# A change to a kernel

A Trainium2 kernel in raw Bass. Each change is traced through the code before it is run; then its result is given, and at the end why.

## The inputs

From the reference program:

~~~python
D_MODEL = 1024
BATCH = 1
SEQ = 512
DEPTH = 2
CHUNK = 64
MIX_WIDTH = D_MODEL
ATT_HEADS = 8
ATT_HEAD_DIM = 64
ATT_WIDTH = ATT_HEADS * ATT_HEAD_DIM
LEFT_CHUNKS = 8
BAND = (LEFT_CHUNKS + 1) * CHUNK
REL_CLIP = 256
RET_HEADS = 4
RET_HEAD_DIM = 128
RET_WIDTH = RET_HEADS * RET_HEAD_DIM
SPLIT_WIDTHS = (ATT_WIDTH, ATT_WIDTH, ATT_WIDTH, ATT_WIDTH,
                RET_WIDTH, RET_WIDTH, RET_WIDTH, RET_WIDTH)
IN_WIDTH = sum(SPLIT_WIDTHS)
EPS = 1e-6
ROPE_BASE = 10000.0
NEG_INF = -1e30
DEPTH_2 = 1
D_MIX = D_MODEL
N_MIXERS = 4
GROUP_W = D_MIX // N_MIXERS
HEAD_DIM = 64
N_HEADS_GROUP = GROUP_W // HEAD_DIM
QK_SCALE = HEAD_DIM ** -0.5
POOL_WINDOWS = (2, 4, 8, 16)
POOL_CH = GROUP_W // len(POOL_WINDOWS)
MAX_WINDOW = 16
RWKV_DECAY_LORA = 64
RWKV_A_LORA = 64
RWKV_GATE_LORA = 128
RWKV_COLS = 3 * GROUP_W + RWKV_DECAY_LORA + RWKV_A_LORA + RWKV_GATE_LORA
RWKV_GN_EPS = 64e-5
GLA_GATE_LORA = 16
GLA_GATE_TAU = 16.0
GLA_COLS = 4 * GROUP_W + GLA_GATE_LORA
def setup_inputs(seed=0):
    out = dict(first_inputs(seed))
    for name, value in second_inputs(seed + 1).items():
        if name != "x":
            out[name + "_2"] = value
    return out
def setup_inputs(seed=0):
    import zlib
    import numpy as np
    out = dict(_drawn_inputs(seed))
    spreads = {}
    factors = {'rel_bias': 6.771,
     'pool_b_2': 8.0,
     'rwkv_w2_2': 2.879,
     'rwkv_k_k_2': 15.825,
     'rwkv_ln_w_2': 2.683,
     'rwkv_ln_b_2': 29.314}
    for name, (base, spread) in spreads.items():
        noise = np.random.default_rng([zlib.crc32(name.encode()), seed]).standard_normal(out[name].shape)
        drawn = base * np.exp(spread * noise) if base else spread * noise
        out[name] = __import__('jax').numpy.asarray(drawn.astype(out[name].dtype))
    for name, factor in factors.items():
        out[name] = (out[name] * factor).astype(out[name].dtype)
    return out
~~~

## The kernel

This version passes the check below. Parts that the changes do not touch are left out, as marked.

~~~python
import itertools
import math
from contextlib import ExitStack
import concourse.bass as bass
import numpy as np
from concourse import mybir
F32 = mybir.dt.float32
F32R = mybir.dt.float32r
I32 = mybir.dt.int32
ALU = mybir.AluOpType
ACT = mybir.ActivationFunctionType
AX_X = mybir.AxisListType.X
P = 128
SEQ = 512
D = 1024
KT = D // P
TT = SEQ // P
CHUNK = 64
CLIP = 256
ATT_HEADS, ATT_DIM = 8, 64
# ... lines 21 to 25 left out
FT = D_FF // P
G = 256
UNIT = 1024
RAW = 4
SPLIT = 3
BANKS = 8
LEVELS = (64, 32, 16, 8, 4, 2, 1)
ORDER = (32, 16, 8, 4, 2, 1, 64, 128, 256)
# ... lines 34 to 37 left out
FFN_NORM, MIX_NORM, LAST_NORM = (2, 4), 3, 6
MID_NORM = FFN_NORM[0]
GAINS = ("gain0", "gain1", "final norm_ffn1", "norm_mix", "norm_ffn2", "final_gain", "norm_final")
NEXT_NORM = {0: 1, 1: MID_NORM, 2: MIX_NORM, 3: 4, 4: LAST_NORM}
# ... lines 42 to 48 stand in the diff
FILL_STEPS = (2, 1, 1, 1) * 4
OUT_STEPS = ((0, 1, 0), (0, 1, 1), (1, 1, 0), (0, 0, 0), (0, 0, 1), (1, 1, 1), (1, 0, 0), (1, 0, 1))
# ... lines 51 to 75 left out
        self.sems, self.count, self.at, self.bank = {}, {}, {}, {}
# ... lines 77 to 80 left out
            self.sems[name] = self.ctx.enter_context(self.nc.semaphore(name.replace(" ", "_")))
# ... lines 82 to 85 left out
    def of(self, name, *key):
        if self.known is None:
            return self.sem(name), 1
        name, value = self.known[(name, *key)]
        return self.sem(name), value
class Engine:
    def __init__(self, e, signals):
        self.e, self.signals, self.last, self.seen = e, signals, None, {}
    def up(self, name, *key, by=1):
        s, sem = self.signals, SHARED_BY.get(name, name)
        s.count[sem] = s.count.get(sem, 0) + by
        s.at[(name, *key)] = self.last = (sem, s.count[sem])
        return s.sem(sem), by
    def mark(self, name, *key):
        if self.last:
            self.signals.at[(name, *key)] = self.last
    def before(self):
        return self.signals.sem(self.last[0]), self.last[1]
    def wait_ge(self, sem, value):
        if value > self.seen.get(sem.name, 0):
            self.seen[sem.name] = value
            self.e.wait_ge(sem, value)
def unit_order(t):
    order = []
# ... lines 110 to 123 left out
    order += mixer_tiles(0, 1)
    order += mixer_tiles(10, 12, 11, 13) + mixer_group(0)
    order += mixer_tiles(14, 16, 15, 17) + [t["w_mix_ga"]]
# ... lines 127 to 133 stand in the diff
        self.nc, self.names, self.at, self.end = nc, names, -(-at // 32) * 32, end
    def room(self, name, *shape, dt=F32):
        self.names[name] = self.names.get(name, 0) + 1
        size = -(-int(np.prod(shape)) * 4 // 32) * 32
        assert self.at + size <= self.end, (name, self.at + size, self.end)
        h = self.nc.alloc_sbuf_tensor_at(f"sb_{name}_{self.names[name]}", [P, *shape], dt, offset=self.at)
        self.at += size
        return h[(slice(None),) * (1 + len(shape))]
class Memory:
    def __init__(self, nc, ctx):
        names = {}
        region = lambda at, end: Region(nc, names, at, end)
        stay = region(nc.sbuf_base, nc.sbuf_usable_end // 32 * 32)
        end = stay.end
# ... lines 148 to 169 left out
        self.banks = [ctx.enter_context(nc.psum_tensor(f"bank{i}", [P, 512], F32)) for i in range(BANKS)]
# ... lines 171 to 205 left out
        m.gate, m.up = r.room("gate", 2, SEQ), r.room("up", 2, SEQ)
        return m
    def mixers(self, region, rotary_at, xg_at, phase_at, end):
        m = self.mix = Stage()
        r = region(phase_at, end)
        m.mixer = r.room("mixer", N_MIXER)
        m.rows = r.room("rows", 2, G)
# ... lines 213 to 221 stand in the diff
            kq, c2 = r.room(f"kq_{name}", 2, 2, SEQ), r.room(f"c_{name}", 2, SEQ)
            k2, q2 = kq[:, 0], kq[:, 1]
# ... lines 224 to 243 left out
        m.tokA, m.tokB = r.room("tokA", TT, 512), r.room("tokB", TT, 512)
# ... lines 245 to 255 left out
        r = region(factors_at, kept_at)
        m.X, m.XT, m.AT = (r.room(n, 4, TT * P) for n in ("X", "XT", "AT"))
        at_AT = r.at - 4 * 4 * TT * P
# ... lines 259 to 265 stand in the diff
        m.U = flat(m.kkE).rearrange("p (a b) -> p a b", b=G)
    def columns(self, name):
        at, n = COLS[name]
        return self.cols[:, at:at + n]
    def col(self, name, i, rows=slice(0, P)):
        if name == GAINS[MID_NORM]:
            return self.mid_gain[:, i:i + 1]
        at = COLS[name][0] + i
        return self.cols[rows, at:at + 1]
    def table(self, name):
        at, n = MIXER[name]
# ... lines 277 to 287 left out
def tiles(ap):
    return ap.rearrange("p (a b) -> p a b", b=P)
# ... lines 290 to 295 left out
    at = slice(m, 2 * m) if right else slice(0, m)
# ... lines 297 to 306 left out
def blk(i):
    return slice(i * P, (i + 1) * P)
# ... lines 309 to 315 left out
def tensor_engine(e, s, mem, units):
    p, of, bank = Engine(e, s), s.of, s.bank
    banks, x = mem.banks, mem.x
    emptied, held, turn, used = [None] * BANKS, set(), [0], [0]
    def take(key, freed_by):
        i = turn[0] % BANKS
        while i in held:
            turn[0] += 1
            i = turn[0] % BANKS
        turn[0] += 1
        if emptied[i]:
            p.wait_ge(*of(*emptied[i]))
        bank[key], emptied[i] = i, freed_by
        return i
    def group(out, pairs, *signal):
        for n, (lhsT, rhs) in enumerate(pairs):
            made = e.matmul(out, lhsT, rhs, start=n == 0, stop=n == len(pairs) - 1)
        if signal:
            made.then_inc(*p.up(*signal))
    def transposes(i, blocks, *signal):
        for n, in_ in enumerate(blocks):
            made = e.transpose(banks[i][:, blk(n)], in_, mem.ident)
        made.then_inc(*p.up(*signal))
    def next_unit():
        n = used[0]
        used[0] += 1
        p.wait_ge(*of("weights split", n))
        width, slot = units[n].shape[-1], n % SPLIT
        return n, mem.w_high[:, slot, 0:width], mem.w_low[:, slot, 0:width]
    def three_passes(out, w, v, first, last):
        e.matmul(out, w[0], v[0], start=first, stop=False)
        e.matmul(out, w[0], v[1], start=False, stop=False)
        return e.matmul(out, w[1], v[0], start=False, stop=last)
    def feature_major(key, freed_by, n_units, k_tiles, rhs, made):
        i, k = take(key, freed_by), 0
        held.add(i)
        for _ in range(n_units):
            n, high, low = next_unit()
            for j in range(high.shape[-1] // P):
                if made(k):
                    p.wait_ge(*of(*made(k)))
                last = three_passes(banks[i][:, :], (high[:, blk(j)], low[:, blk(j)]), rhs(k), k == 0,
# ... lines 358 to 362 left out
    def feature_steps(key, freed_by, k_tiles, rhs, made):
        i = take(key, freed_by)
        held.add(i)
        n, high, low = next_unit()
        for k in range(k_tiles):
            p.wait_ge(*of(*made(k)))
            last = three_passes(banks[i][:, :], (high[:, blk(k)], low[:, blk(k)]), rhs(k), k == 0, k == k_tiles - 1)
# ... lines 370 to 376 left out
    def token_major(name, key, pieces, norm):
# ... lines 378 to 380 left out
        for u in range(KT // 2):
            n, high, low = next_unit()
            step = 0
            for j in range(2):
                k, c = 2 * u + j, slice(j * 512, (j + 1) * 512)
                for t, i in enumerate(out):
                    a = (mem.xg_high[:, k, blk(t)], mem.xg_low[:, k, blk(t)])
                    last = three_passes(banks[i][:, :], a, (high[:, c], low[:, c]), k == 0, k == KT - 1)
# ... lines 389 to 448 left out
        for _ in token_major("rv", n, 1, n):
# ... lines 450 to 475 left out
        for _ in beside:
# ... lines 477 to 542 left out
        for _ in filling:
# ... lines 544 to 570 left out
        order = [(what, f) for f in range(FT) for what in ("gate", "up")]
# ... lines 572 to 583 left out
    def mixers():
# ... lines 585 to 597 left out
        def linear_attention(name, fill):
# ... lines 599 to 606 left out
            def scores(n):
                size, x2 = ORDER[n], m.E2[n % 2]
                p.wait_ge(*of("factors", name, n))
                if size <= 64:
                    two = [take(("pairs", name, n, k), ("pairs taken", name, n, k)) for k in range(2)]
                    for g in range(2):
                        for t in range(TT):
                            for k, i in enumerate(two):
                                et, at = x2[64 * k:64 * k + 64, g, blk(t)], g * G + t * 64
                                made = e.matmul(banks[i][:, at:at + 64].rearrange("p (n c) -> p n c", c=size), et,
# ... lines 617 to 637 left out
            last = len(ORDER) - 1
            for half in range(2):
                i = take(("mixed", name, half), ("mixed landed", name, half))
                p.wait_ge(*of("near done", name))
                p.wait_ge(*of("far", name, last, 3))
# ... lines 643 to 659 left out
        def gla_steps():
# ... lines 661 to 666 left out
            for f in range(2):
                i = take(("gla gate", f), ("gla sized", f))
                p.wait_ge(*of("gla a landed"))
# ... lines 670 to 682 left out
        def rwkv_steps():
            for f in range(8):
                projected("rwkv", f, "rwkv landed", f)
                yield
        def operand_steps():
            yield
            for f in range(2):
                for what, r in (("sigma", slice(0, 64)), ("a gate", slice(64, 128))):
                    i = take((what, f), (what, f))
                    p.wait_ge(*of("rwkv tanh"))
# ... lines 693 to 700 left out
            for half in range(2):
                i = take(("gate out", half), ("g tok", half))
                p.wait_ge(*of("rwkv sigmoid"))
# ... lines 704 to 715 left out
            for t in range(TT):
                for f in range(2):
                    at = 4 * t + 2 * f
# ... lines 719 to 725 stand in the diff
                next(projections)
            elif n < 3:
                next(values_g)
                next(projections)
            elif n < 6:
                next(projections)
                if n > 3:
                    next(projections, None)
# ... lines 734 to 741 stand in the diff
        inverse(m)
        p.mark("TensorE at", "recurrence")
        recurrence(m)
    def inverse(m):
# ... lines 746 to 768 left out
        def side_products():
            for h in HEADS:
# ... lines 771 to 774 left out
                p.wait_ge(*of("tokB", TT - 1))
# ... lines 776 to 782 left out
        for size in (2, 4, 8, 16, 32):
            half_of = lambda ap, right, size=size: lambda t: halves(ap[:, blk(t)], size, right)
            compact = lambda b, t, size=size: b[:, t * 64:(t + 1) * 64].rearrange("p (n c) -> p n c", c=size)
            def product(h):
                p.wait_ge(*of("below", size, h))
                p.wait_ge(*of("X made", size, h))
                per_tile(("Pm product", size, h), ("Pm", size, h), tile_of(m.CT[:, h % 2, :]), tile_of(m.X[:, h, :]),
                         whole)
            def updates(h):
                p.wait_ge(*of("Pm", size, h))
                p.wait_ge(*of("XT made", size, h))
# ... lines 794 to 808 left out
        for _ in side:
            pass
        for h in HEADS:
            p.wait_ge(*of("Gv", h))
            p.wait_ge(*of("XT made", 64, h))
            per_tile(("W1 product", h), ("W1", h), tile_of(m.XT[:, h, :]),
                     lambda t: m.Gv[:, h, t * 64:(t + 1) * 64], cols64)
            r = slice(64 * (h % 2), 64 * (h % 2) + 64)
# ... lines 817 to 843 stand in the diff
        for c in range(n_chunks):
            t, r = c // 2, slice(64 * (c % 2), 64 * (c % 2) + 64)
            i = take(("carried", c), ("U", c))
# ... lines 847 to 851 left out
            if c % 2 == 0:
                o = take(("rwkv out", t), ("rwkv out landed", t))
                held.add(o)
            for f in range(2):
# ... lines 856 to 862 stand in the diff
                for f in range(2):
                    lo, hi = blk(f), slice(G + f * P, G + (f + 1) * P)
                    group(banks[i][:, lo], [(m.tokA[r, t, hi], m.tokB[r, t, hi]),
                                            (m.tokB[r, t, lo], m.U[r, t, lo])], "S step", c)
            if c % 2 == 1:
                p.wait_ge(*of("U", c))
                p.wait_ge(*of("M_rb", 3))
                for h in HEADS:
# ... lines 871 to 873 left out
                    made = e.matmul(banks[o][:, o_cols], m.M_rb[:, h, blk(t)], m.U[:, t, o_cols], start=False,
                                    stop=True, skip_group_check=True)
                made.then_inc(*p.up("rwkv out", t))
# ... lines 877 to 901 stand in the diff
        transposes(i, [m.y_tok["rwkv"][:, t, blk(f)] for f in range(2)], "turned y", "rwkv", t)
    p.wait_ge(*of("ones"))
# ... lines 904 to 910 left out
def vector_engine(e, s, mem, units):
    v, of, x = Engine(e, s), s.of, mem.x
    done, used = [0], [0]
    def bank(*key):
        return mem.banks[s.bank[key]]
    def tt(out, a, b, op, *signal):
        v.wait_ge(*v.before())
        e.tensor_tensor(out, a, b, op).then_inc(*v.up(*signal))
# ... lines 919 to 921 left out
    def stt(out, a, scalar, b, op0, op1, *signal):
        v.wait_ge(*v.before())
        e.scalar_tensor_tensor(out=out, in0=a, scalar=scalar, in1=b, op0=op0, op1=op1).then_inc(*v.up(*signal))
# ... lines 925 to 927 left out
    def reduce(out, in_, *signal):
        v.wait_ge(*v.before())
        e.tensor_reduce(out, in_, AX_X, ALU.add).then_inc(*v.up(*signal))
    def scan(out, data, *signal):
        v.wait_ge(*v.before())
        e.tensor_tensor_scan(out, mem.table("restart"), data, 0.0, ALU.mult, ALU.add).then_inc(*v.up(*signal))
# ... lines 934 to 938 left out
    def fence(*key):
        v.mark("VectorE at", *key)
        for name in ("TensorE at", "ScalarE at", "GpSimdE at"):
            if s.known and (name, *key) in s.known:
                v.wait_ge(*of(name, *key))
    def split_through(end):
        while done[0] < min(end, len(units)):
# ... lines 946 to 948 left out
            v.wait_ge(*of("weights high", n))
            tt(mem.w_low[:, slot, 0:width], mem.raw[:, n % RAW, 0:width],
               mem.w_high[:, slot, 0:width].bitcast(F32), ALU.subtract, "weights split", n)
    def use(n=1):
        for _ in range(n):
            split_through(used[0] + SPLIT)
            used[0] += 1
    def xg_low(norm, f):
        v.wait_ge(*of("xg high", norm, f))
# ... lines 958 to 1000 left out
    def layers_normed(f):
        v.wait_ge(*of("mid ready"))
        stt(x[:, f, :], x[:, f, :], mem.col("final_gain", f), mem.inv_mid, ALU.mult, ALU.mult, *STEP)
# ... lines 1004 to 1009 stand in the diff
        if NEXT_NORM[n] != LAST_NORM:
# ... lines 1011 to 1028 left out
        for part in (part1, part2, part3):
            stt(m.angle, m.turns, -part, m.angle, ALU.mult, ALU.add, *STEP)
        ts(m.angle, m.angle, math.pi * (1 - 1e-7), -math.pi * (1 - 1e-7), ALU.min, ALU.max, "angle")
    def layer(n):
# ... lines 1033 to 1069 left out
        for _ in product("rv", 1):
# ... lines 1071 to 1087 left out
        for _ in beside:
# ... lines 1089 to 1097 left out
        def turn_output(t):
            part = (slice(None), slice(None), blk(t))
# ... lines 1100 to 1102 left out
        def filler():
# ... lines 1104 to 1150 left out
        for _ in filling:
# ... lines 1152 to 1166 left out
        last = len(OUT_STEPS) - 1
# ... lines 1168 to 1194 left out
    def mixers():
# ... lines 1196 to 1281 left out
        q2, k2, c2, _ = m.operands["hgrn"]
        low = m.E2[0]
        for f in range(2):
# ... lines 1285 to 1291 left out
            v.wait_ge(*of("hgrn sigmoid", f))
# ... lines 1293 to 1297 left out
        v.wait_ge(*of("hgrn logs"))
        tt(c2, c2, low, ALU.add, *STEP)
        def gla_steps():
            q2, k2, c2, v2 = m.operands["gla"]
            for f in range(2):
                use()
                v.wait_ge(*of("gla q", f))
# ... lines 1305 to 1307 left out
                v.wait_ge(*of("gla k", f))
# ... lines 1309 to 1311 left out
            v.wait_ge(*of("gla a", 0))
            tt(m.ga[0:16, :], bank("gla a", 0)[0:16, :], mem.inv_rms[0:16, :], ALU.mult, "gla a landed")
            for f in range(2):
                v.wait_ge(*of("gla gate", f))
                ts(c2[:, f, :], bank("gla gate", f)[:, :], mem.col("gla_b", f), 0.0, ALU.add, ALU.min, "gla low", f)
            yield
            v.wait_ge(*of("gla logs"))
            tt(flat(c2), flat(c2), flat(v2[:, 0:2, :]), ALU.subtract, *STEP)
            yield
        values_h, others, values_g = value_steps("hgrn"), gla_steps(), value_steps("gla")
# ... lines 1322 to 1332 left out
        def rwkv_steps():
            for f in range(8):
                shifted = m.shifted[:, f % 2, :]
                use()
                v.wait_ge(*of("rwkv", f))
                if f >= 2:
                    v.wait_ge(*of("rwkv own", f - 2))
                tt(shifted, bank("rwkv", f)[:, :], mem.inv_rms, ALU.mult, "rwkv landed", f)
                v.wait_ge(*of("rwkv own", f))
                stt(m.mixed[:, f, 1:], shifted[:, 0:SEQ - 1], mem.col("rwkv_mu", f), m.mixed[:, f, 1:],
                    ALU.mult, ALU.add, "rwkv mixed", f)
                yield
        rr, rk, kk, eI = m.mixed[:, 0:2, :], m.mixed[:, 2:4, :], m.bI, m.rE
        def operand_steps():
            yield
            norms = small[:, 176:192]
            v.wait_ge(*of("key norm"))
            ts(norms, bank("key norm")[:, 0:16], 1e-24, None, ALU.max, ALU.bypass, "key floored")
            yield
            v.wait_ge(*of("sigma", 1))
            for f in range(2):
                scan(m.cum[:, f, :], m.sigma[:, f, :], "sigma summed", f)
            tt(m.tmp, m.cum, m.sigma, ALU.subtract, "sigma before")
            for f in range(2):
                v.wait_ge(*of("key turned", f))
                stt(kk[:, f, :], rk[:, f, :], mem.col("rwkv_k_k", f), bank("key turned", f)[:, :], ALU.mult, ALU.mult,
                    "key scaled", f)
            yield
            v.wait_ge(*of("a gate", 1))
            v.wait_ge(*of("rwkv exps"))
            tt(m.kkE, kk, m.tmp, ALU.mult, *STEP)
            tt(m.bI, kk, m.a_gate, ALU.mult, *STEP)
            stt(m.bI, m.bI, -1.0, eI, ALU.mult, ALU.mult, *STEP)
            yield
            for f in range(2):
                ts(m.tmp[:, f, :], m.a_gate[:, f, :], 1.0, mem.col("rwkv_k_a", f), ALU.subtract, ALU.mult, *STEP)
                stt(rk[:, f, :], m.tmp[:, f, :], 1.0, rk[:, f, :], ALU.add, ALU.mult, *STEP)
                stt(m.sigma[:, f, :], rr[:, f, :], mem.col("rwkv_r_k", f), rk[:, f, :], ALU.mult, ALU.mult, *STEP)
            yield
# ... lines 1372 to 1378 stand in the diff
                finish_hgrn()
                next(projections)
            elif n < 3:
                next(values_g)
                next(projections)
            elif n < 6:
                next(projections)
# ... lines 1386 to 1393 stand in the diff
        recurrence(m)
    def inverse(m, finish_gla):
        fence("inverse")
# ... lines 1397 to 1399 left out
        def first_pairs(what, ap, h, mask, *signal):
            v.wait_ge(*of(what + " product", h))
            v.wait_ge(*v.before())
            e.copy_predicated(tiles(ap), over_tiles(mask).bitcast(I32), tiles(bank(what, h)[:, :])).then_inc(*v.up(*signal))
# ... lines 1404 to 1421 left out
        for size in (2, 4, 8, 16, 32):
            def update(what, ap, right, h):
                part = halves(ap, size, right)
# ... lines 1425 to 1434 left out
        for _ in side:
            pass
        for h in HEADS:
            r = slice(64 * (h % 2), 64 * (h % 2) + 64)
            v.wait_ge(*of("W2T product", h))
            ts(m.W2T[r, :, h // 2, :], tiles(bank("W2T product", h)[r, :]), 1.0, None, ALU.mult, ALU.bypass, "W2T", h)
    def recurrence(m):
        fence("recurrence")
# ... lines 1443 to 1460 stand in the diff
            per_head = lambda ap: ap.unsqueeze(2).to_broadcast([P, 4, 64])
            v.wait_ge(*of("rwkv out landed", t))
# ... lines 1463 to 1468 left out
            v.wait_ge(*of("rwkv root", t))
            recip(var, var, *STEP)
            tt(heads(out), heads(out), per_head(var), ALU.mult, *STEP)
            v.wait_ge(*of("gate ready"))
# ... lines 1473 to 1479 stand in the diff
        n_chunks = SEQ // CHUNK
        for c in range(n_chunks):
            t, r = c // 2, slice(64 * (c % 2), 64 * (c % 2) + 64)
# ... lines 1483 to 1489 stand in the diff
                v.wait_ge(*of("faded", c))
# ... lines 1491 to 1493 left out
            if c % 2 == 1:
                for _ in finishing:
                    pass
                finishing = finish_tile(t)
# ... lines 1498 to 1505 stand in the diff
            pass
        for f in range(KT):
            if f % 4 == 0:
                use()
            v.wait_ge(*of("mix last", f))
# ... lines 1511 to 1529 left out
def scalar_engine(e, s, mem, units, t):
    a, of, x = Engine(e, s), s.of, mem.x
    done, used = [0], [0]
    def bank(*key):
        return mem.banks[s.bank[key]]
    def act(out, in_, *signal, func=ACT.Identity, scale=1.0, bias=0.0, accum=None):
        if a.last:
            a.wait_ge(*a.before())
        e.activation(out, in_, func, bias=bias, scale=scale, accum_out=accum).then_inc(*a.up(*signal))
    STEP = ("ScalarE step",)
    def fence(*key):
        a.mark("ScalarE at", *key)
        for name in ("TensorE at", "VectorE at", "GpSimdE at"):
            if s.known and (name, *key) in s.known:
                a.wait_ge(*of(name, *key))
    def split_through(end):
        while done[0] < min(end, len(units)):
# ... lines 1547 to 1549 left out
            a.wait_ge(s.loads(f"weights {n % RAW}"), 16 * (n // RAW + 1))
            if n >= SPLIT:
                a.wait_ge(*of("weights used", n - SPLIT))
            act(mem.w_high[:, n % SPLIT, 0:width], mem.raw[:, n % RAW, 0:width], "weights high", n)
    def use(n=1):
        for _ in range(n):
            split_through(used[0] + SPLIT)
            used[0] += 1
    def x_made(norm, f):
        if norm == 0:
            a.wait_ge(s.loads(f"x load {f}"), 16)
        else:
            a.wait_ge(*of("out added", BEFORE_NORM[norm], f))
# ... lines 1563 to 1570 left out
        before = TIME_BEFORE.get(norm)
# ... lines 1572 to 1605 left out
    def added(n, f):
# ... lines 1607 to 1619 left out
    def layer(n):
# ... lines 1621 to 1627 left out
        def product(name, pieces):
            for u in range(KT // 2):
                use()
                for piece in range(pieces):
                    if u == KT // 2 - 1 and piece == pieces - 1:
                        for i in range(TT):
                            if landed(name, i) == name + " landed by S":
                                a.wait_ge(*of(name, n))
                                a.wait_ge(*of("rms side", n))
                                act(m.tok[name][:, i, :], bank(name, n, i)[:, :], landed(name, i), n, i,
                                    scale=mem.inv_rms_t[:, i:i + 1],
                                    func=ACT.Silu if name == "rg" else ACT.Identity)
                    yield
        for _ in product("rv", 1):
# ... lines 1642 to 1658 left out
        for _ in beside:
# ... lines 1660 to 1718 left out
        for _ in filling:
# ... lines 1720 to 1728 left out
        last = len(OUT_STEPS) - 1
# ... lines 1730 to 1749 left out
    def mixers():
# ... lines 1751 to 1754 left out
        def linear_attention(name, fill):
            q2, k2, c2, v2 = m.operands[name]
            fill(0)
            def factor(n):
# ... lines 1759 to 1761 left out
                scale = 1.0 if name == "hgrn" else 1.0 / 16
# ... lines 1763 to 1797 left out
        def value_steps(name):
            for u in range(KT // 2):
                use()
                if u == KT // 2 - 1:
                    a.wait_ge(*of("v", name))
                    for i in range(TT):
                        act(m.operands[name][3][:, i, :], bank("v", name, i)[:, :], "v landed by S", name, i,
                            scale=mem.inv_rms_t[:, i:i + 1])
# ... lines 1806 to 1809 left out
        q2, k2, c2, _ = m.operands["hgrn"]
        low = m.E2[0]
        for f in range(2):
            use()
            a.wait_ge(*of("hgrn q landed", f))
            act(q2[:, f, :], q2[:, f, :], "hgrn silu", f, func=ACT.Silu)
            use()
            a.wait_ge(*of("hgrn k landed", f))
# ... lines 1818 to 1822 left out
        def gla_steps():
# ... lines 1824 to 1830 left out
            for f in range(2):
                a.wait_ge(*of("gla low", f))
# ... lines 1833 to 1838 left out
        values_h, others, values_g = value_steps("hgrn"), gla_steps(), value_steps("gla")
        def fill_hgrn(n):
            if n == 0:
# ... lines 1842 to 1844 left out
                for f in range(2):
                    for r in (slice(0, 64), slice(64, 128)):
                        a.wait_ge(*of("pool out", f, r.start))
                        act(m.y_pool[r, f, :], bank("pool out", f, r.start)[r, :], "y pool", f, r.start,
                            scale=mem.col("pool_scale", f, r), bias=small[r, 168 + f:169 + f])
# ... lines 1850 to 1856 left out
        def rwkv_steps():
            for f in range(8):
                use()
                a.wait_ge(*of("rwkv landed", f))
                a.wait_ge(*of("kept"))
                act(m.mixed[:, f, :], m.shifted[:, f % 2, :], "rwkv own", f, scale=small[:, 100 + f:101 + f])
                yield
        def operand_steps():
            a.wait_ge(*of("rwkv mixed", 7))
            act(m.mixed[0:64, 6, :], m.mixed[0:64, 6, :], "rwkv tanh", func=ACT.Tanh)
            act(m.mixed[:, 7, :], m.mixed[:, 7, :], "rwkv sigmoid", func=ACT.Sigmoid)
            a.wait_ge(*of("xg read", MIX_NORM))
            for f in range(2):
                act(m.kI[:, f, :], m.mixed[:, 2 + f, :], "key squares", func=ACT.Square, scale=mem.col("rwkv_k_k", f))
            yield
            for f in range(2):
                for what, out, bias in (("sigma", m.sigma, "rwkv_w0"), ("a gate", m.a_gate, "rwkv_a0")):
                    a.wait_ge(*of(what + " in", f))
                    act(out[:, f, :], bank(what, f)[:, :], what, f, func=ACT.Sigmoid, bias=mem.col(bias, f))
            a.wait_ge(*of("key norm"))
            a.wait_ge(*of("key inverse"))
            act(heads(flat(m.kI)), small[:, 176:192].unsqueeze(2).to_broadcast([P, 16, 64]), "key spread")
            yield
            for half in range(2):
                a.wait_ge(*of("gate out", half))
                act(m.g_tok[:, 2 * half:2 * half + 2, :], groups_of(bank("gate out", half)[:, :], G),
                    "g tok", half)
            yield
            a.wait_ge(*of("sigma before"))
            act(m.eB, m.cum, *STEP, func=ACT.Exp, scale=-HALF_E)
            act(m.rE, m.cum, *STEP, func=ACT.Exp, scale=HALF_E)
            act(m.tmp, m.tmp, "rwkv exps", func=ACT.Exp, scale=-HALF_E)
            yield
            yield
# ... lines 1891 to 1897 stand in the diff
                finish_hgrn()
                next(projections)
# ... lines 1900 to 1902 left out
            elif n < 6:
                next(projections)
# ... lines 1905 to 1918 stand in the diff
        preset("XT", m.XT, "mixed")
        inverse(m, finish_gla)
        recurrence(m)
    def inverse(m, finish_gla):
        fence("inverse")
        for i in range(TT):
            for name, out in (("tokA", m.tokA), ("tokB", m.tokB)):
                a.wait_ge(*of(name + " turned", i))
                act(out[:, i, :], bank(name, i)[:, :], name, i)
        finish_gla()
        def side_products():
            for h in HEADS:
                yield
                a.wait_ge(*of("Gv product", h))
                a.wait_ge(*of("y made", "gla"))
# ... lines 1934 to 1949 left out
        for _ in side:
# ... lines 1951 to 1953 left out
            act(m.W1[:, :, h * 64:(h + 1) * 64], groups_of(bank("W1 product", h)[:, 0:TT * 64], 64), "W1", h)
    def recurrence(m):
# ... lines 1956 to 1970 stand in the diff
            a.wait_ge(*of("rwkv var", i))
# ... lines 1972 to 1978 stand in the diff
        filler, finishing = output_parts(), iter(())
        n_chunks = SEQ // CHUNK
        for c in range(n_chunks):
            if c < n_chunks - 1:
                if c >= 2:
                    a.wait_ge(*of("S", c - 1))
# ... lines 1985 to 1991 stand in the diff
                a.wait_ge(*of("rwkv out", i))
                act(m.y_tok["rwkv"][:, i, :], bank("rwkv out", i)[:, 0:G], "rwkv out landed", i)
                for _ in finishing:
                    pass
                finishing = finish_tile(i)
# ... lines 1997 to 2004 stand in the diff
            pass
# ... lines 2006 to 2026 left out
def gpsimd_engine(e, s, mem, t):
    g, of = Engine(e, s), s.of
    STEP = ("GpSimdE step",)
    def tt(out, a, b, op, *signal):
        if g.last:
            g.wait_ge(*g.before())
        e.tensor_tensor(out, a, b, op).then_inc(*g.up(*signal))
    def fence(*key):
        g.mark("GpSimdE at", *key)
        for name in ("TensorE at", "VectorE at", "ScalarE at"):
            if s.known and (name, *key) in s.known:
                g.wait_ge(*of(name, *key))
# ... lines 2039 to 2095 left out
    def inverse(m):
# ... lines 2097 to 2103 left out
        for size in (2, 4, 8, 16, 32):
            for h in HEADS:
                g.wait_ge(*of("Pm product", size, h))
                if h < 2:
                    g.wait_ge(*of("AT", h + 2))
# ... lines 2109 to 2123 stand in the diff
    layer(0)
    layer(1)
# ... lines 2126 to 2128 left out
def sync_engine(e, s, mem, units, t):
    q, of, x = Engine(e, s), s.of, mem.x
    def load_unit(n):
        if n >= RAW:
            q.wait_ge(*of("weights split", n - RAW))
        e.dma_start(mem.raw[:, n % RAW, 0:units[n].shape[-1]], units[n]).then_inc(s.loads(f"weights {n % RAW}"), 16)
# ... lines 2135 to 2150 left out
        mem, units = Memory(nc, ctx), unit_order(t)
# ... lines 2152 to 2172 left out
        at, n = MIXER[name]
# ... lines 2174 to 2185 left out
def layouts(inputs):
    a = {k: np.asarray(v) for k, v in inputs.items()}
    def tiles(w, m=P):
        k, n = w.shape
        return w.reshape(k // P, P, n // m, m).transpose(2, 1, 0, 3).reshape(n // m, P, -1)
# ... lines 2191 to 2221 left out
    feature_cols = ((0, 256), (1280, 2304), (256, 512), (512, 768), (2304, 2560), (2560, 2816))
    out["w_mix_f"] = np.concatenate([tiles(w[:, lo:hi]) for lo, hi in feature_cols])
# ... lines 2224 to 2232 stand in the diff
    out["gla_w2"] = a["gla_w2_2"][0]
    out["pool_w"] = a["pool_w_2"][0].reshape(2, P, 64).transpose(1, 0, 2)
# ... lines 2235 to 2245 left out
    _, known = program(None)
    nc, _ = program(known)
    got = run_bass_kernel_spmd(nc, [arrays], core_ids=[0]).results[0]["outT"]
    return got.transpose(2, 1, 0).reshape(1, SEQ, D)
~~~

## The check

Each version is built for the chip and then run in the instruction-level simulator with its race detector on. The run must end, and the outputs must be finite and agree with the reference within bounds. A version can fail by a data race, a semaphore race, a deadlock, NaN or inf, wrong values, a read of memory that it has not written, or a refusal by the build. The simulator fills memory that was never written with NaN and refuses most reads of bytes that still belong to an earlier tile.

## Change 1, to the kernel above

~~~diff
--- before.py
+++ after.py
@@ -42,7 +42,9 @@
 BEFORE_NORM = {b: a for a, b in NEXT_NORM.items()}
 TIME_BEFORE = {1: 0, 2: 1, MIX_NORM: 2, 4: MIX_NORM, LAST_NORM: 4}
 ATT_STEPS = [(j, q) for j in range(ATT_HEADS // 2) for q in range(TT)]
-ONE_PART = (2, 4, 6)
+FILLED = 6
+EARLY = (("pool", 0), ("pool", 1), ("hgrn", 0), ("hgrn", 1))
+EARLY_STEPS = (2, 2, 2, 1)
 RET_STEPS = (("s", 0, 0), ("s", 0, 1), ("s", 0, 2), ("s", 0, 3), ("s", 1, 0), ("v", 0), ("s", 1, 1), ("v", 1), ("s", 1, 2),
              ("s", 1, 3), ("v", 2), ("v", 3))
 QK_ORDER = (0, 4, 1, 5, 2, 6, 3, 7)
@@ -127,7 +129,8 @@
     values, projections = mixer_group(1), mixer_tiles(*range(2, 10))
     order += values[0:2] + projections[0:1]
     order += [values[2], projections[1], values[3]] + projections[2:]
-    order += [t["w_mix_out"][f] for f in range(KT)] + [t["w_mix_out_rwkv"][u] for u in range(2)]
+    order += [t["w_mix_out"][f] for f in range(KT // 2)]
+    order += [t["w_mix_out_late"][y, u] for y in range(2) for u in range(2)]
     return order + feed_forward(1)
 class Region:
     def __init__(self, nc, names, at, end):
@@ -213,9 +216,18 @@
         m.lora = r.room("lora", 2, G)
         m.gla_w2 = r.room("gla_w2", G)
         m.pool_w = r.room("pool_w", 2, 64)
+        pool_at = r.at
         m.y_pool = r.room("y_pool", 2, SEQ)
-        m.ga = r.room("ga", SEQ)
+        high_at = r.at
+        m.hgrn_high = r.room("hgrn_high", 2, SEQ, dt=F32R)
+        m.ga = region(high_at, end).room("ga", SEQ)
+        hgrn_at = r.at
         m.y_tok = {name: r.room(f"y_{name}", TT, G) for name in ("hgrn", "rwkv", "gla")}
+        m.pool_high = region(hgrn_at + 4 * TT * G, end).room("pool_high", 2, SEQ, dt=F32R)
+        m.pool_low, m.hgrn_low = (region(at, end).room(name, 2, SEQ, dt=F32R)
+                                  for at, name in ((pool_at, "pool_low"), (hgrn_at, "hgrn_low")))
+        m.early = [(m.pool_high[:, f, :], m.pool_low[:, f, :]) for f in range(2)]
+        m.early += [(m.hgrn_high[:, f, :], m.hgrn_low[:, f, :]) for f in range(2)]
         first_at = r.at
         m.operands = {}
         for name in ("hgrn", "gla"):
@@ -259,7 +271,7 @@
         m.CT = r.room("CT", 2, TT * P)
         m.W1 = region(at_AT, kept_at).room("W1", TT, G)
         r = region(y_at, kept_at)
-        m.y_high, m.y_low = (r.room(part, KT, SEQ, dt=F32R) for part in ("y_high", "y_low"))
+        m.y_high, m.y_low = (r.room(part, 4, SEQ, dt=F32R) for part in ("y_high", "y_low"))
         m.offset = r.room("offset", TT, G)
         free_k = flat(m.kI)
         m.S, m.S1, *m.fades = (tiles(free_k[:, n * 256:(n + 1) * 256]) for n in range(4))
@@ -719,7 +731,22 @@
                     group(banks[i][:, at:at + 2], [(m.sigma[:, f, blk(t)], mem.table("same_head")[:, 0:P:64])],
                           "bonus in")
             yield
-        projections, operand_prep = rwkv_steps(), operand_steps()
+        def early_outputs():
+            for f in range(KT):
+                i = take(("early out", f), ("early added", f))
+                if f % 2 == 0:
+                    n, high, low = next_unit()
+                for k in range(4):
+                    p.wait_ge(*of("y low", *EARLY[k]))
+                    c = blk(4 * (f % 2) + k)
+                    last = three_passes(banks[i][:, :], (high[:, c], low[:, c]), m.early[k], k == 0, k == 3)
+                if f % 2:
+                    last.then_inc(*p.up("weights used", n))
+                    p.mark("early out", f)
+                else:
+                    last.then_inc(*p.up("early out", f))
+                yield
+        projections, operand_prep, early = rwkv_steps(), operand_steps(), early_outputs()
         def fill_gla(n):
             if n == 0:
                 next(values_g)
@@ -734,8 +761,17 @@
                 if n == 5:
                     p.mark("xg read", MIX_NORM)
             else:
+                for _ in range(EARLY_STEPS[n - 6]):
+                    next(early)
                 next(operand_prep)
+            if n == 4:
+                for f in range(2):
+                    i = take(("turned y", "hgrn", f), ("y low", "hgrn", f))
+                    p.wait_ge(*of("y made", "hgrn"))
+                    transposes(i, [m.y_tok["hgrn"][:, t, blk(f)] for t in range(TT)], "turned y", "hgrn", f)
         linear_attention("gla", fill_gla)
+        for _ in early:
+            pass
         for _ in operand_prep:
             pass
         p.mark("TensorE at", "inverse")
@@ -817,27 +853,29 @@
             per_tile(("W2T product", h), ("W2T", h), lambda t: m.tokA[:, t, h * 64:(h + 1) * 64],
                      tile_of(m.XT[:, h, :]), lambda b, t: b[r, blk(t)])
     def recurrence(m):
-        for name in ("hgrn", "gla"):
-            for f in range(2):
-                i = take(("turned y", name, f), ("y low", name, f))
-                p.wait_ge(*of("y made", name))
-                transposes(i, [m.y_tok[name][:, t, blk(f)] for t in range(TT)], "turned y", name, f)
-        y_signal = [("y low", "pool", 0), ("y low", "pool", 1), ("y low", "hgrn", 0), ("y low", "hgrn", 1),
-                    ("y low", "gla", 0), ("y low", "gla", 1)]
+        for f in range(2):
+            i = take(("turned y", "gla", f), ("y low", "gla", f))
+            p.wait_ge(*of("y made", "gla"))
+            transposes(i, [m.y_tok["gla"][:, t, blk(f)] for t in range(TT)], "turned y", "gla", f)
+        def late_product(key, f, freed_by, y_done, first_k):
+            if f % 4 == 0:
+                late[0] = next_unit()
+            n, high, low = late[0]
+            i = take((key, f), freed_by)
+            for k in range(2):
+                p.wait_ge(*of(*y_done[k]))
+                c = blk(2 * (f % 4) + k)
+                last = three_passes(banks[i][:, :], (high[:, c], low[:, c]),
+                                    (m.y_high[:, first_k + k, :], m.y_low[:, first_k + k, :]), k == 0, k == 1)
+            if f % 4 == 3:
+                last.then_inc(*p.up("weights used", n))
+                p.mark(key, f)
+            else:
+                last.then_inc(*p.up(key, f))
+        late = [None]
         def output_parts():
             for f in range(KT):
-                i = take(("mix out", f), ("mix added", f))
-                held.add(i)
-                n, high, low = next_unit()
-                for k in range(6):
-                    p.wait_ge(*of(*y_signal[k]))
-                    last = three_passes(banks[i][:, :], (high[:, blk(k)], low[:, blk(k)]),
-                                        (m.y_high[:, k, :], m.y_low[:, k, :]), k == 0, k == 5)
-                    if k == 2:
-                        yield
-                last.then_inc(*p.up("weights used", n))
-                p.mark("mix out", f)
-                held.discard(i)
+                late_product("mix out", f, ("mix added", f), [("y low", "gla", k) for k in range(2)], 0)
                 yield
         filler = output_parts()
         n_chunks = SEQ // CHUNK
@@ -856,7 +894,8 @@
                 made = e.matmul(banks[o][r, blk(f)], m.rE[:, f, 64 * c:64 * c + 64], m.S[:, f, :],
                                 start=f == 0, stop=False, skip_group_check=True)
             made.then_inc(*p.up("S read", c))
-            next(filler, None)
+            if c < FILLED:
+                next(filler)
             if c < n_chunks - 1:
                 i = take(("S step", c), ("S", c + 1))
                 p.wait_ge(*of("U", c))
@@ -877,25 +916,11 @@
                 held.discard(o)
                 if t:
                     finish_tile(m, t - 1)
-            if c not in ONE_PART:
-                next(filler, None)
         for _ in filler:
             pass
         finish_tile(m, TT - 1)
         for f in range(KT):
-            if f % 4 == 0:
-                n, high, low = next_unit()
-            i = take(("mix last", f), ("out added", MIX_NORM, f))
-            p.wait_ge(*of("y low", "rwkv", TT - 1))
-            for k in range(2):
-                c = blk(2 * (f % 4) + k)
-                last = three_passes(banks[i][:, :], (high[:, c], low[:, c]),
-                                    (m.y_high[:, 6 + k, :], m.y_low[:, 6 + k, :]), k == 0, k == 1)
-            if f % 4 == 3:
-                last.then_inc(*p.up("weights used", n))
-                p.mark("mix last", f)
-            else:
-                last.then_inc(*p.up("mix last", f))
+            late_product("mix last", f, ("out added", MIX_NORM, f), [("y low", "rwkv", TT - 1)] * 2, 2)
     def finish_tile(m, t):
         i = take(("turned y", "rwkv", t), ("y low", "rwkv", t))
         p.wait_ge(*of("rwkv gated", t))
@@ -1004,6 +1029,10 @@
     def rounded_low(low, value, high, *key):
         v.wait_ge(*of("y high", *key))
         tt(low, value, high.bitcast(F32), ALU.subtract, "y low", *key)
+    def weighed_low(low, high, name, f):
+        v.wait_ge(*of("y high", name, f))
+        stt(low, bank("turned y", name, f)[:, :], mem.col(name + "_norm", f), high.bitcast(F32), ALU.mult, ALU.subtract,
+            "y low", name, f)
     def added(n, f, factor):
         v.wait_ge(*of("out", n, f))
         stt(x[:, f, :], bank("out", n, f)[:, :], factor, x[:, f, :], ALU.mult, ALU.add, "out added", n, f)
@@ -1372,7 +1401,16 @@
             tt(m.kI, rk, eI, ALU.mult, *STEP)
             tt(m.rE, rr, m.eB, ALU.mult, "rE")
             yield
-        projections, operand_prep = rwkv_steps(), operand_steps()
+        def early_outputs():
+            use()
+            yield
+            for f in range(KT):
+                v.wait_ge(*of("early out", f))
+                tt(x[:, f, :], x[:, f, :], bank("early out", f)[:, :], ALU.add, "early added", f)
+                if f % 2 and f < KT - 1:
+                    use()
+                yield
+        projections, operand_prep, early = rwkv_steps(), operand_steps(), early_outputs()
         def fill_gla(n):
             if n == 0:
                 next(values_g)
@@ -1386,8 +1424,18 @@
                 if n > 3:
                     next(projections, None)
             else:
+                for _ in range(EARLY_STEPS[n - 6]):
+                    next(early)
                 next(operand_prep)
+            if n == 4:
+                for f in range(2):
+                    rounded_low(m.pool_low[:, f, :], m.y_pool[:, f, :], m.pool_high[:, f, :], "pool", f)
+                v.wait_ge(*of("turned y", "hgrn", 1))
+                for f in range(2):
+                    weighed_low(m.hgrn_low[:, f, :], m.hgrn_high[:, f, :], "hgrn", f)
         finish_gla = linear_attention("gla", fill_gla)
+        for _ in early:
+            pass
         for _ in operand_prep:
             pass
         inverse(m, finish_gla)
@@ -1443,18 +1491,14 @@
         small, out_r = mem.small, m.y_tok["rwkv"]
         memset(m.S, 0.0, "S", 0)
         for f in range(2):
-            rounded_low(m.y_low[:, f, :], m.y_pool[:, f, :], m.y_high[:, f, :], "pool", f)
-        for k, (name, f) in enumerate((name, f) for name in ("hgrn", "gla") for f in range(2)):
-            v.wait_ge(*of("y high", name, f))
-            stt(m.y_low[:, 2 + k, :], bank("turned y", name, f)[:, :], mem.col(name + "_norm", f), m.y_high[:, 2 + k, :],
-                ALU.mult, ALU.subtract, "y low", name, f)
+            weighed_low(m.y_low[:, f, :], m.y_high[:, f, :], "gla", f)
         def output_parts():
             for f in range(KT):
-                use()
+                if f % 4 == 0:
+                    use()
                 yield
                 v.wait_ge(*of("mix out", f))
                 tt(x[:, f, :], x[:, f, :], bank("mix out", f)[:, :], ALU.add, "mix added", f)
-                yield
         def finish_tile(t):
             out, squares = out_r[:, t, :], m.U[:, t, :]
             mean, var = small[:, 128 + 8 * t:132 + 8 * t], small[:, 132 + 8 * t:136 + 8 * t]
@@ -1473,7 +1517,7 @@
             tt(out, out, m.g_tok[:, t, :], ALU.mult, *STEP)
             tt(out, out, m.offset[:, t, :], ALU.add, "rwkv gated", t)
             yield
-            part = (slice(None), slice(6, 8), blk(t))
+            part = (slice(None), slice(2, 4), blk(t))
             rounded_low(m.y_low[part], tiles(bank("turned y", "rwkv", t)[:, 0:G]), m.y_high[part], "rwkv", t)
             yield
         filler, finishing = output_parts(), iter(())
@@ -1483,7 +1527,8 @@
             v.wait_ge(*of("carried", c))
             v.wait_ge(*of("W1", 3))
             tt(m.U[r, t, :], bank("carried", c)[r, 0:G], m.W1[r, t, :], ALU.add, "U", c)
-            next(filler, None)
+            if c < FILLED:
+                next(filler)
             if c < n_chunks - 1:
                 v.wait_ge(*of("S step", c))
                 tt(m.S1, tiles(bank("S step", c)[:, 0:G]), m.S, ALU.add, *STEP)
@@ -1498,8 +1543,6 @@
                 if c == n_chunks - 1:
                     next(finishing)
                     next(finishing)
-            if c not in ONE_PART:
-                next(filler, None)
         for _ in filler:
             pass
         for _ in finishing:
@@ -1891,7 +1934,14 @@
             a.wait_ge(*of("bonus in"))
             act(small[:, 112:128], bank("bonus")[:, 0:16], "bonus")
             yield
-        projections, operand_prep = rwkv_steps(), operand_steps()
+        def early_outputs():
+            use()
+            yield
+            for f in range(KT):
+                if f % 2 and f < KT - 1:
+                    use()
+                yield
+        projections, operand_prep, early = rwkv_steps(), operand_steps(), early_outputs()
         def fill_gla(n):
             if n == 0:
                 next(values_g)
@@ -1905,14 +1955,25 @@
                 if n > 3:
                     next(projections, None)
             else:
+                for _ in range(EARLY_STEPS[n - 6]):
+                    next(early)
                 next(operand_prep)
                 if n == 6:
                     bend_gate("gla")
+            if n == 4:
+                for f in range(2):
+                    act(m.pool_high[:, f, :], m.y_pool[:, f, :], "y high", "pool", f)
+                for f in range(2):
+                    a.wait_ge(*of("turned y", "hgrn", f))
+                    act(m.hgrn_high[:, f, :], bank("turned y", "hgrn", f)[:, :], "y high", "hgrn", f,
+                        scale=mem.col("hgrn_norm", f))
         def preset(name, out, behind):
             a.wait_ge(*(of(behind, "gla", len(ORDER) - 1) if name == "X" else of(behind, "gla", 1)))
             for h in HEADS:
                 act(tiles(out[:, h, :]), over_tiles(mem.ident), name + " preset")
         finish_gla = linear_attention("gla", fill_gla)
+        for _ in early:
+            pass
         for _ in operand_prep:
             pass
         preset("X", m.X, "factors read")
@@ -1956,15 +2017,12 @@
         fence("recurrence")
         small = mem.small
         for f in range(2):
-            act(m.y_high[:, f, :], m.y_pool[:, f, :], "y high", "pool", f)
-        for k, (name, f) in enumerate((name, f) for name in ("hgrn", "gla") for f in range(2)):
-            a.wait_ge(*of("turned y", name, f))
-            act(m.y_high[:, 2 + k, :], bank("turned y", name, f)[:, :], "y high", name, f,
-                scale=mem.col(name + "_norm", f))
+            a.wait_ge(*of("turned y", "gla", f))
+            act(m.y_high[:, f, :], bank("turned y", "gla", f)[:, :], "y high", "gla", f, scale=mem.col("gla_norm", f))
         def output_parts():
             for f in range(KT):
-                use()
-                yield
+                if f % 4 == 0:
+                    use()
                 yield
         def finish_tile(i):
             var = small[:, 132 + 8 * i:136 + 8 * i]
@@ -1972,7 +2030,7 @@
             act(var, var, "rwkv root", i, func=ACT.Sqrt, scale=1.0 / 64, bias=GN_EPS)
             yield
             yield
-            part = (slice(None), slice(6, 8), blk(i))
+            part = (slice(None), slice(2, 4), blk(i))
             a.wait_ge(*of("turned y", "rwkv", i))
             act(m.y_high[part], tiles(bank("turned y", "rwkv", i)[:, 0:G]), "y high", "rwkv", i)
             yield
@@ -1985,7 +2043,8 @@
                 for f in range(2):
                     act(m.fades[c % 2][:, f, :], mem.table("same_head"), "faded", c,
                         scale=m.eB[:, f, 64 * c + 63:64 * c + 64])
-            next(filler, None)
+            if c < FILLED:
+                next(filler)
             next(finishing, None)
             if c % 2 == 1:
                 i = c // 2
@@ -1997,8 +2056,6 @@
                 if c == n_chunks - 1:
                     next(finishing)
                     next(finishing)
-            if c not in ONE_PART:
-                next(filler, None)
         for _ in filler:
             pass
         for _ in finishing:
@@ -2109,15 +2166,17 @@
                     below(size, h + 2)
                 elif size < 32:
                     below(2 * size, h - 2)
-    def recurrence(m):
-        fence("recurrence")
         bonus = mem.small[:, 112:128]
+        g.wait_ge(*of("y made", "gla"))
+        g.wait_ge(*of("tokB", TT - 1))
         for i in range(TT):
             tt(heads(m.offset[:, i, :]), heads(m.tokB[:, i, G:]),
                bonus[:, 4 * i:4 * i + 4].unsqueeze(2).to_broadcast([P, 4, 64]), ALU.mult, *STEP)
         tt(m.offset, m.offset, over_tiles(m.rows[:, 1, :]), ALU.add, *STEP)
         tt(m.offset, m.offset, m.g_tok, ALU.mult, *STEP)
         tt(m.g_tok, m.g_tok, over_tiles(m.rows[:, 0, :]), ALU.mult, "gate ready")
+    def recurrence(m):
+        fence("recurrence")
         pool_squares(NEXT_NORM[MIX_NORM])
     e.dma_start(mem.shared, t["shared"]).then_inc(s.loads("shared tables"), 16)
     e.dma_start(mem.layers[0].positions, t["positions"]).then_inc(s.loads("shared tables"), 16)
@@ -2224,9 +2283,9 @@
     out["w_mix_ga"] = tiles(np.pad(w[:, 3328:], ((0, 0), (0, P - 16))))[0]
     out["w_mix_tok"] = np.concatenate([groups(w[:, 768:1280]), groups(w[:, 2816:3328])])
     w = a["w_out_2"][0]
-    out["w_mix_out"] = tiles(np.concatenate([w[0:512], w[768:1024]]))
-    out["w_mix_out_rwkv"] = tiles(w[512:768], 512).reshape(2, P, 2, 4, P).transpose(
-        0, 1, 3, 2, 4).reshape(2, P, UNIT)
+    out["w_mix_out"] = tiles(w[0:512]).reshape(KT // 2, 2, P, 512).transpose(0, 2, 1, 3).reshape(KT // 2, P, UNIT)
+    out["w_mix_out_late"] = np.stack([tiles(w[lo:lo + 256], 512).reshape(2, P, 2, 4, P).transpose(
+        0, 1, 3, 2, 4).reshape(2, P, UNIT) for lo in (768, 512)])
     out["rows"] = np.stack([np.broadcast_to(a[k][0], (P, G)) for k in
                             ("rwkv_ln_w_2", "rwkv_ln_b_2")], axis=1)
     out["lora"] = np.stack([np.concatenate([a["rwkv_w2_2"][0], a["rwkv_a2_2"][0]]), a["rwkv_g2_2"][0]], 1)
~~~

### Trace

1. The hunks, in order.
 - Constants: `ONE_PART` goes; `FILLED = 6`, `EARLY` and `EARLY_STEPS` arrive.
 - Unit order: four `w_mix_out` units, then four `w_mix_out_late[y, u]`.
 - Memory: `hgrn_high` is new with `ga` over it; `pool_low` over `y_pool`, `hgrn_low` over `y_hgrn`, `pool_high` over `y_rwkv`; `y_high`/`y_low` shrink from 8 to 4 tiles, and `offset` moves down.
 - TensorE: `early_outputs`, hgrn transposes at `n == 4`, `late_product`.
 - VectorE: `weighed_low`, early adds into `x`, low parts at `n == 4`.
 - ScalarE: high parts at `n == 4`, matching `use` calls.
 - GpSimdE: the `offset`/`g_tok` work moves from recurrence into inverse.
 - Host: two weight layouts.

2. Weight layout. `tiles(w[0:512])` is (8, P, 512). Reshaping to (4, 2, P, 512) and transposing gives a unit holding two f values of four 128-blocks. The read is `blk(4 * (f % 2) + k)`: f=0 takes blocks 0..3, f=1 blocks 4..7, f=7 blocks 4..7 of unit 3. `EARLY` is pool, pool, hgrn, hgrn, rows 0..511. The late stack has lo=768 (gla), then 512 (rwkv), each (u, P, f4, k, P), read with `blk(2 * (f % 4) + k)`. Block 7 ends at 1024. Orders agree.

3. Unit counts. The order has 4 early, 2 gla and 2 rwkv units. VectorE early: one `use()` at the start, then f=1, 3, 5, making 4. ScalarE: the same. TensorE takes a unit at f=0, 2, 4, 6. Late: `f % 4 == 0` gives 2 on each engine, and the "mix last" loop gives 2 more. Counts match.

4. Can the weight ring lock? `use` for unit u splits through u+2, and ScalarE then needs "weights used" u-1. At n=6 `use` for E0 needs the last rwkv projection, issued by TensorE at n<6. At n=7 `use` for E1 needs E0, whose last product (f=1) TensorE issues at n=6. TensorE's E0 and E1 were split by the last projections' lookahead. In recurrence, `use` of the second gla unit comes on the fifth `next` (c=4) and needs f=3, issued at c=3. No cycle.

5. Does the early data exist in time? At `n == 4` ScalarE writes `pool_high` from `y_pool`, which it wrote itself during hgrn; `act` waits for its predecessor. VectorE waits on "y high" and writes `pool_low` in place over `y_pool`, element on element. TensorE waits "y made" hgrn and transposes `y_hgrn`; ScalarE waits "turned y" for each f and writes `hgrn_high`. VectorE runs `v.wait_ge(*of("turned y", "hgrn", 1))` before either `hgrn_low` write. As matmuls complete in order per the Trainium skill (TensorE), f=1 done means both transposes have read `y_hgrn`. That line closes the overlay.

6. `ga` under `hgrn_high`: its reader is the "gla gate" product, earlier on TensorE than the hgrn transposes whose semaphore ScalarE waits for. `pool_high` under `y_rwkv`: `y_rwkv` is printed as first written by "rwkv out landed" in recurrence, after a fence on TensorE that follows the drained `early` generator. Whether an unprinted line uses `y_rwkv` as scratch earlier cannot be seen.

7. Operands. `weighed_low` reads one PSUM tensor, one SBUF tensor and a column scalar; the skill's PSUM page permits one PSUM tensor input. Its output is fp32-sized in SBUF. The matmul operands carry F32R tiles.

8. Writing `x` early: is some reader of the old `x` still running? The norm's squares and `xg` precede `inv_rms` and the projections; "early out" follows those projections on TensorE, so VectorE's wait orders them. Later `x` readers on ScalarE come after "out added". Closed.

9. Early banks. `early out` is not held; each product is finished before the next take, and its bank waits for "early added". VectorE lags one f: at n=6 it adds f=0 while TensorE emits 0 and 1; at n=7 it adds 1 before it waits for 2. A reuse of f=1's bank therefore never needs a later product. Odd f marks the "weights used" count, which the same last matmul raises.

10. Recurrence banks. Could dropping the second `next(filler)` stall TensorE on its own adder? TensorE emits mix 0..5 by c=5; VectorE has added 0..4. Let mix 5 sit in bank b. Later takes: S step 5 (b+1), turned 1 (b+2), carried 6 (b+3), rwkv out 3 (b+4, just released), S step 6 (b+5), carried 7 (b+6), turned 2 (b+7). Mix 6 then takes b and waits "mix added" 5. VectorE reaches that add after draining tile 2 and two steps of tile 3. Tile 2 needs "turned y" 2, already issued; the printed needs of tile 3's steps are ScalarE results and "gate ready". So the add of f=5 comes, and mix 6 follows. No deadlock, though the margin is exactly one bank.

11. GpSimdE's moved work. It waits "y made" gla and "tokB" 3. `bonus` and `g_tok` were finished by ScalarE before its "inverse" mark. GpSimdE's fence in `inverse` is in lines left out. "y made" gla comes from `finish_gla` in the inverse stage, before any recurrence fence, so no cycle arises. VectorE still waits "gate ready" before using `g_tok` and `offset`. What lies under `offset` at `y_at` plus 16384 bytes during inverse is set by lines left out; `W1` stands in another region, and the "y made" gla wait fits the gla operands lying there. Not decidable further.

12. Rwkv slices: `slice(2, 4)` on both VectorE and ScalarE, read by `first_k = 2`; gla uses 0 and 1. Room of 4 suffices. The mixer region grows by 2048 bytes; the total cannot be formed.

13. Nothing printed fails. The riskiest new accesses are GpSimdE's `offset` writes in inverse, guarded by `g.wait_ge(*of("y made", "gla"))`, and the overlay of `hgrn_low`, closed by the wait for the second transpose. The forecast is a pass, with doubt left on `offset`'s unseen neighbours and on space.

Verdict before the run: it passes the check (chance of passing: 79 in 100).

### Result

The version passed the check. It also gave the right result on a Trainium2 chip.

## Why change 1 passed

A near version deadlocked:

~~~text
DeadlockException: Deadlock detected!
simulate(): machine quiescent with 13 timeline(s) still parked — deadlock:
  Core 0: DVE waits for ACT, ACT waits for PE, PE waits for DVE.
  Core 0: DVE is stuck at I-10965 (EventSemaphore, just before kernel.py:943): weights_high (Sem197) is 180 and must be >= 181. ACT I-14101 (Activation, kernel.py:1581) would add 1, but comes 11 instructions after I-14084, where ACT is stuck; 70 more instructions would add to it.
  Core 0: ACT is stuck at I-14084 (EventSemaphore, just before kernel.py:1581): pairs (Sem116) is 50 and must be >= 52. PE I-6126 (Matmult, kernel.py:344) would add 1, but PE is stuck at it; 9 more instructions would add to it.
[cut]
~~~

From that version to this one:

~~~diff
--- before.py
+++ after.py
@@ -1406,8 +1406,8 @@
             yield
             for f in range(KT):
+                v.wait_ge(*of("early out", f))
+                tt(x[:, f, :], x[:, f, :], bank("early out", f)[:, :], ALU.add, "early added", f)
                 if f % 2 and f < KT - 1:
                     use()
-                v.wait_ge(*of("early out", f))
-                tt(x[:, f, :], x[:, f, :], bank("early out", f)[:, :], ALU.add, "early added", f)
                 yield
         projections, operand_prep, early = rwkv_steps(), operand_steps(), early_outputs()
~~~

The tightest place is VectorE's `early_outputs`. Its `use()` waits for "weights high" of a later unit, which ScalarE writes only when it reaches that point in its own program. ScalarE may be waiting there for "pairs" from TensorE, whose banks can still await VectorE's "early added".

The near version ran `use()` at odd f before `tt(x[:, f, :], x[:, f, :], bank("early out", f)[:, :], ALU.add, "early added", f)`. Its message shows the cycle. DVE wants `weights_high` 181 and sees 180. The ACT instruction that would add it, I-14101, comes 11 instructions after I-14084, where ACT is stuck with `pairs` at 50 of 52. PE is stuck at I-6126, which would add to it, and waits for DVE. The message does not name PE's semaphore; it is likely "early added", through `p.wait_ge(*of(*emptied[i]))` in `take`, and the f is not shown.

In the passing version the same wait and add stand before `use()`. TensorE's bank is released before VectorE blocks on ScalarE, so the pair products, ScalarE and the weight split can proceed. The rule comes from the code and the message: a wait must not precede the release that its producer needs indirectly.

The trace in hindsight. The forecast was right. Step 9 came nearest: "at n=7 it adds 1 before it waits for 2" is one of the adds that the near version delayed, but the step compared it with the next product and not with `use()`. Step 4 tested the weight ring against "weights used" only, and did not follow ScalarE's wait for "pairs" ahead of "weights high"; the cycle that the near version ran into was never tested.

Steps 6 and 11 rested partly on left-out lines: earlier uses of `y_rwkv`, the memory beneath `offset`, and the region of `W1`. The pass on simulator and chip settles those doubts and the space total of step 12 for this version.

To carry over. When bank-releasing work is interleaved with a weight prefetch that waits on another engine, follow that engine's earlier waits as well as the weight ring. Check that the release comes before the prefetch if those waits depend on the bank.
